# A change to a kernel

A Trainium2 kernel in Tile. Each change is traced through the code before it is run; then its result is given, and at the end why.

## The inputs

From the reference program:

~~~python
D_MODEL = 1024
BATCH = 1
SEQ = 512
DEPTH = 2
CTX_LEN = 256
GRID_W = 64
HEAD_DIM = 64
A_HEADS = 8
A_KV_HEADS = 2
A_GROUP = A_HEADS // A_KV_HEADS
A_WINDOW = 128
A_BLOCK = 128
B_HEADS = 4
NA_ROWS = 8
NA_COLS = 16
NA_QCOLS = 16
C_HEADS = 4
C_Q_RANK = 256
C_KV_RANK = 128
C_NOPE = 64
C_ROPE = 32
C_V = 64
C_BLOCK = 128
MIX_WIDTH = A_HEADS * HEAD_DIM + B_HEADS * HEAD_DIM + C_HEADS * C_V
IN_WIDTHS = (A_HEADS * HEAD_DIM, A_KV_HEADS * HEAD_DIM, A_KV_HEADS * HEAD_DIM,
             B_HEADS * HEAD_DIM, B_HEADS * HEAD_DIM, B_HEADS * HEAD_DIM,
             C_Q_RANK, C_KV_RANK, C_ROPE)
IN_WIDTH = (A_HEADS + 2 * A_KV_HEADS + 3 * B_HEADS) * HEAD_DIM + C_Q_RANK + C_KV_RANK + C_ROPE
D_FF = 4 * D_MODEL
N_MOD = 6
ROPE_BASE = 10000.0
EPS = 1e-6
NEG_INF = -1e30
kernel_name = 'hybrid_dit_parallel_head_groups'
_drawn_inputs = setup_inputs
def setup_inputs(seed: int = 0) -> dict:
    key = jax.random.key(seed)
    ks = jax.random.split(key, 19)
    def nrm(k, shape, s):
        return jax.random.normal(k, shape, jnp.float32) * s
    def gain(k, shape):
        return 1.0 + 0.1 * jax.random.normal(k, shape, jnp.float32)
    return {
        'x': nrm(ks[0], (BATCH, SEQ, D_MODEL), 1.0),
        'c': nrm(ks[1], (BATCH, D_MODEL), 1.0),
        'ctx': nrm(ks[2], (BATCH, CTX_LEN, D_MODEL), 1.0),
        'c_ctx': nrm(ks[3], (D_MODEL,), 1.0),
        'w_ada': nrm(ks[4], (DEPTH, D_MODEL, N_MOD * D_MODEL), 0.5 * D_MODEL ** -0.5),
        'b_ada': nrm(ks[5], (DEPTH, N_MOD * D_MODEL), 0.02),
        'norm1_g': gain(ks[6], (DEPTH, D_MODEL)),
        'norm2_g': gain(ks[7], (DEPTH, D_MODEL)),
        'w_in': nrm(ks[8], (DEPTH, D_MODEL, IN_WIDTH), D_MODEL ** -0.5),
        'attn_sink': nrm(ks[9], (DEPTH, A_HEADS), 0.5),
        'na_rpb': nrm(ks[10], (DEPTH, B_HEADS, 2 * NA_ROWS - 1, 2 * NA_COLS - 1), 0.2),
        'mla_q_norm_g': gain(ks[11], (DEPTH, C_Q_RANK)),
        'mla_w_uq': nrm(ks[12], (DEPTH, C_Q_RANK, C_HEADS * (C_NOPE + C_ROPE)), C_Q_RANK ** -0.5),
        'mla_kv_norm_g': gain(ks[13], (DEPTH, C_KV_RANK)),
        'mla_w_ukv': nrm(ks[14], (DEPTH, C_KV_RANK, C_HEADS * (C_NOPE + C_V)), C_KV_RANK ** -0.5),
        'w_out': nrm(ks[15], (DEPTH, MIX_WIDTH, D_MODEL), MIX_WIDTH ** -0.5),
        'w_mlp_in': nrm(ks[16], (DEPTH, D_MODEL, D_FF), D_MODEL ** -0.5),
        'w_mlp_out': nrm(ks[17], (DEPTH, D_FF, D_MODEL), D_FF ** -0.5),
        'final_norm_g': gain(ks[18], (D_MODEL,)),
    }
def setup_inputs(seed=0):
    import zlib
    import numpy as np
    out = dict(_drawn_inputs(seed))
    spreads = {}
    factors = {'norm1_g': 6.081,
     'attn_sink': 8.0,
     'na_rpb': 8.0,
     'mla_q_norm_g': 8.0,
     'mla_w_uq': 2.701,
     'mla_kv_norm_g': 8.0}
    for name, (base, spread) in spreads.items():
        noise = np.random.default_rng([zlib.crc32(name.encode()), seed]).standard_normal(out[name].shape)
        drawn = base * np.exp(spread * noise) if base else spread * noise
        out[name] = __import__('jax').numpy.asarray(drawn.astype(out[name].dtype))
    for name, factor in factors.items():
        out[name] = (out[name] * factor).astype(out[name].dtype)
    return out
~~~

## The kernel

This version passes the check below. Parts that the changes do not touch are left out, as marked.

~~~python
import numpy as np
from contextlib import ExitStack
import concourse.bass as bass
import concourse.tile as tile
from concourse import mybir
from concourse._compat import with_exitstack
F32 = mybir.dt.float32
F32R = mybir.dt.float32r
AF = mybir.ActivationFunctionType
ALU = mybir.AluOpType
AX = mybir.AxisListType
PSUM = bass.MemoryType.PSUM
DRAM = bass.MemoryType.DRAM
P = 128
D = 1024
SEQ = 512
CTX = 256
DEPTH = 2
GRID_W = 64
D_FF = 4096
KC = D // P
# ... lines 22 to 28 stand in the diff
    x_in, ctx_in, cT, w_ada, brow, g1T, g2T, w_in, sinkb, rpbx, qgT, kvgT,
    w_uq, w_ukv, w_out, w_mlp_in, w_mlp_out, fgain,
    ident_in, ropeA, ropeC, maskA_in, maskB_in, out,
):
    nc = tc.nc
    V, A, G, T = nc.vector, nc.scalar, nc.gpsimd, nc.tensor
    cp = ctx.enter_context(tc.tile_pool(name="cp", bufs=1))
    sb = ctx.enter_context(tc.tile_pool(name="sb", bufs=1))
    pp = ctx.enter_context(tc.tile_pool(name="pp", bufs=1, space=PSUM))
    dp = ctx.enter_context(tc.tile_pool(name="dp", bufs=1, space=DRAM))
    def bc(ap):
# ... lines 40 to 59 stand in the diff
        return t_
    ct = const([KC, 32], cT, "ct")
    ident = const([P], ident_in, "ident")
    xt = []
    for t in range(6):
        t_ = cp.tile([P, D], F32, name=f"x{t}")
        src = x_in[t * P:(t + 1) * P, :] if t < 4 else ctx_in[(t - 4) * P:(t - 3) * P, :]
        nc.sync.dma_start(t_, src)
        xt.append(t_)
    g1 = const([DEPTH, KC], g1T.rearrange("l p k -> p l k"), "g1")
    g2 = const([DEPTH, KC], g2T.rearrange("l p k -> p l k"), "g2")
    qg = const([DEPTH, 2], qgT.rearrange("l p k -> p l k"), "qg")
    kvg = const([DEPTH, 1], kvgT.rearrange("l p k -> p l k"), "kvg")
    sink = const([DEPTH, 8], sinkb.rearrange("l p h -> p l h"), "sink")
    nsink = cp.tile([P, DEPTH, 8], F32, name="nsink")
# ... lines 75 to 141 stand in the diff
        V.tensor_scalar(r, ss, 1.0 / n, EPS, ALU.mult, ALU.add)
        G.tensor_tensor(r, r, mhalf[:, 0:ss.shape[1]], ALU.pow)
        return r
    def norm_xn(tiles):
        ss = small(2 * len(tiles), "ss", 4)
        xn = []
        for i, t in enumerate(tiles):
            pr = (page(512, name="xn"), page(512, name="xn"))
            for h in range(2):
                A.activation(pr[h], xt[t][:, h * 512:(h + 1) * 512], AF.Square,
                             accum_out=ss[:, 2 * i + h:2 * i + h + 1])
# ... lines 153 to 161 left out
    def norm_T(groups, l, which):
        xns = [norm_xn(g) for g in groups]
        cols = mod_cols(l, which)
        ntok = P * sum(len(g) for g in groups)
        hh, hl = [], []
        for k in range(KC):
            hi = page(ntok, F32R, "hh")
            lo = page(ntok, F32R, "hl")
            off = 0
            for g, xn in zip(groups, xns):
                n = P * len(g)
                pt = ps_t()
# ... lines 174 to 180 stand in the diff
                        a_, s_ = cols(k, w)
                        V.tensor_scalar(tf[:, c0:c1], pt[:, c0:c1], a_, s_, ALU.mult, ALU.add)
                A.copy(hi[:, off:off + n], tf)
                G.tensor_tensor(lo[:, off:off + n], tf, bc(hi[:, off:off + n]), ALU.subtract)
                off += n
            hh.append(hi)
            hl.append(lo)
        return hh, hl
    def load_split(src, shape):
        raw = raw_tile(shape)
        for dst_sl, s_ in src:
            nc.sync.dma_start(raw[dst_sl], s_)
        hi = w_tile(shape, "wh")
        lo = w_tile(shape, "wl")
        A.copy(hi, raw)
        V.tensor_tensor(lo, raw, bc(hi), ALU.subtract)
        return hi, lo
    ALLP = slice(None)
    def w3(l, c0, n, k0, nk):
        return w_in[l, k0 * P:(k0 + nk) * P, c0:c0 + n].rearrange("(k p) c -> p k c", p=P)
    def feat_chunk(l, h, c0, ntok):
        hh, hl = h
        wh, wl = load_split([(ALLP, w3(l, c0, P, 0, KC))], [KC, P])
        segs = [(0, 512)] if ntok == 512 else [(0, 384), (384, 384)]
        res = []
        for s0, n in segs:
            ps = ps_d()
            for k in range(KC):
                T.matmul(ps[:, :n], wh[:, k, :], hh[k][:, s0:s0 + n], start=(k == 0), stop=False)
                T.matmul(ps[:, :n], wh[:, k, :], hl[k][:, s0:s0 + n], start=False, stop=False)
                T.matmul(ps[:, :n], wl[:, k, :], hh[k][:, s0:s0 + n], start=False, stop=(k == KC - 1))
            res.append((ps, s0, n))
        return res
# ... lines 214 to 227 stand in the diff
                continue
            nx = min(512, s0 + n) - s0
            r0, nr = s0 // GRID_W, nx // GRID_W
            dst = t_[:, 0:512].rearrange("p (b r c) -> p r b c", b=4, r=8)[:, r0:r0 + nr]
            A.activation(dst, ps[:, :nx].rearrange("p (r b c) -> p r b c", b=4, c=16), AF.Copy, scale=scale)
            if nx < n:
                A.activation(t_[:, s0 + nx:s0 + n], ps[:, nx:n], AF.Copy, scale=scale)
        return t_
    H0, H1 = slice(0, 64), slice(64, 128)
    def stack_q(t_, n):
        outs = []
        for own, oth in ((H0, H1), (H1, H0)):
            q_ = page(n, F32R, "qs")
            A.copy(q_[own], t_[own])
            V.tensor_tensor(q_[oth], t_[own], bc(q_[own]), ALU.subtract)
            outs.append(q_)
        return outs
    def dup_k(t_, n):
        outs = []
        for own, oth in ((H0, H1), (H1, H0)):
            kh = page(n, F32R, "kh")
            kl = page(n, F32R, "kl")
            A.copy(kh[own], t_[own])
            A.copy(kh[oth], t_[own])
            V.tensor_tensor(kl[own], t_[own], bc(kh[own]), ALU.subtract)
            V.tensor_copy(kl[oth], bc(kl[own]))
            outs.append((kh, kl))
        return outs
    def tok_major(t_):
        v_ = page(768, name="vtok")
        for b0, nb in ((0, 4), (4, 2)):
            pt = ps_t()
            for b in range(nb):
                T.transpose(pt[:, b * P:(b + 1) * P], t_[:, (b0 + b) * P:(b0 + b + 1) * P], ident)
            V.tensor_copy(v_[:, b0 * P:(b0 + nb) * P], pt[:, :nb * P])
        return v_
    evac_flip = [0]
    def evac_copy(dst, src):
        evac_flip[0] ^= 1
        if evac_flip[0]:
            A.copy(dst, src)
        else:
            V.tensor_copy(dst, src)
    def att_unit(rows, vap, put, sinkcols=None):
        m = [small(4, "m0", 6), small(4, "m1", 6)]
        sm = small(4, "sm", 6)
# ... lines 274 to 280 stand in the diff
                ps = ps_s()
                np_ = len(row["passes"])
                for j, (lh, rh) in enumerate(row["passes"]):
                    T.matmul(ps[:, :n], lh, rh[:, c0:c0 + n], start=(j == 0), stop=(j == np_ - 1))
                dst = p_[:, off:off + n]
                acc = m[i % 2][:, r:r + 1]
                if mask is None:
                    V.tensor_scalar(dst, ps[:, :n], 0.0, init, ALU.add, ALU.min, accum_out=acc)
                else:
                    src = ps[:, :n]
                    if len(mask.shape) == 3:
                        nb = mask.shape[1]
                        src = src.rearrange("p (b c) -> p b c", b=nb)
# ... lines 294 to 309 left out
        for r, p_ in enumerate(pts):
# ... lines 311 to 324 left out
        pv = ps_v()
        for i, kb in enumerate(order):
# ... lines 327 to 330 left out
            pt = ps_t()
            for r in range(4):
                if have[r]:
                    T.transpose(pt[:, r * P:(r + 1) * P], pts[r][:, pos[r][kb]:pos[r][kb] + P], ident)
            pT = sb.tile([P, 512], F32, tag="pT", name="pT", bufs=3)
            if qb - qa == 2:
                evac_copy(pT, pt)
            else:
                evac_copy(pT.rearrange("p (h q) -> p h q", h=2)[:, :, qa * P:qb * P],
                          pt.rearrange("p (h q) -> p h q", h=2)[:, :, qa * P:qb * P])
            for hs in range(2):
                T.matmul(pv[64 * hs:64 * hs + 64, qa * P:qb * P], vap(kb, hs),
                         pT[:, (2 * hs + qa) * P:(2 * hs + qb) * P],
                         start=(i == 0), stop=(i == len(order) - 1), tile_position=(0, 64 * hs))
        put(pv)
    def nsink_col(sinkcols, r):
        return sinkcols[1][:, r // 2, r % 2:r % 2 + 1]
    def put_split(src, hi, lo):
        A.copy(hi, src)
        V.tensor_tensor(lo, src, bc(hi), ALU.subtract)
    def w_out_part(l, OT, chunks, tiles, gates):
        for dh in range(2):
            cs = slice(dh * 512, (dh + 1) * 512)
            ws = []
            for i in range(0, len(chunks), 2):
                c = chunks[i]
                if c < 4:
                    src = [((slice(64 * h, 64 * h + 64), ALLP, ALLP),
                            w_out[l, h * 256 + c * 64:h * 256 + c * 64 + 128, cs].rearrange("(j p) n -> p j n", p=64))
                           for h in range(2)]
                else:
                    src = [(ALLP, w_out[l, c * P:(c + 2) * P, cs].rearrange("(j p) n -> p j n", p=P))]
                ws.append(load_split(src, [2, 512]))
            for t in tiles:
                ps = ps_d()
                ts_ = slice(t * P, (t + 1) * P)
                n = len(chunks)
                for i, c in enumerate(chunks):
                    wh, wl = ws[i // 2]
                    oh, ol = OT[c]
                    T.matmul(ps, oh[:, ts_], wh[:, i % 2, :], start=(i == 0), stop=False)
                    T.matmul(ps, oh[:, ts_], wl[:, i % 2, :], start=False, stop=False)
                    T.matmul(ps, ol[:, ts_], wh[:, i % 2, :], start=False, stop=(i == n - 1))
# ... lines 374 to 380 stand in the diff
    rC = cp.tile([96, 2, 512], F32, name="ropeC")
    nc.sync.dma_start(rC, ropeC)
    maskA = const([3, P], maskA_in, "maskA")
# ... lines 384 to 456 stand in the diff
            sc_ = (sink[:, l, :].rearrange("p (g j) -> p g j", g=2)[:, :, 2 * jp:2 * jp + 2],
                   nsink[:, l, :].rearrange("p (g j) -> p g j", g=2)[:, :, 2 * jp:2 * jp + 2])
            for n in range(4 if last else 6):
                rows = []
                for i, hd in enumerate(heads):
                    q_ = QA[hd][:, n * P:(n + 1) * P]
                    kh, kl = KA[i // 2]
                    segs = [(512, 256, None)]
                    if n < 4:
                        b0, b1 = max(n - 1, 0), min(n + 1, 3)
                        m0 = b0 - (n - 1)
                        segs.append((b0 * P, (b1 - b0 + 1) * P, maskA[:, m0:m0 + b1 - b0 + 1, :]))
                    rows.append(dict(passes=[(q_, kh), (q_, kl)], segs=segs))
                def put(pv, n=n, jp=jp):
# ... lines 471 to 478 stand in the diff
            hi = page(768, F32R, "cth")
            lo = page(768, F32R, "ctl")
            gcol = qg[:, l, b:b + 1] if b < 2 else kvg[:, l, 0:1]
            for t0, nt in ((0, 4), (4, 2)):
                if last and b < 2 and t0 == 4:
                    continue
                pt = ps_t()
# ... lines 486 to 492 stand in the diff
            cT_.append((hi, lo))
        R = slice(64, 96)
        krf = page(768, name="krf")
        for t0, nt in ((0, 4), (4, 2)):
            pt = ps_t()
            for i in range(nt):
                T.transpose(pt[0:32, i * P:(i + 1) * P], craw[t0 + i][:, 384:416], ident)
# ... lines 500 to 506 stand in the diff
            lo = page(n, F32R, "upl")
            if perm:
                r_ = raw.rearrange("p (h s c) -> p s h c", h=4, s=2)
                A.copy(hi.rearrange("p (s h c) -> p s h c", h=4, s=2), r_)
                V.tensor_tensor(lo.rearrange("p (s h c) -> p s h c", h=4, s=2), r_,
                                bc(hi).rearrange("p (s h c) -> p s h c", h=4, s=2), ALU.subtract)
                return hi, lo
            A.copy(hi, raw)
            V.tensor_tensor(lo, raw, bc(hi), ALU.subtract)
# ... lines 516 to 520 left out
        for tt in range(6):
            ps = ps_d()
            ts_ = slice(tt * P, (tt + 1) * P)
            o_ = ps[:, :256]
# ... lines 525 to 530 left out
        for p_ in range(2):
            QC, KCp = [], []
            kres = []
            for s0 in (0, 384):
                ps = ps_d()
                sl = slice(s0, s0 + 384)
                l0, l1 = ukv[0][:, p_ * P:(p_ + 1) * P], ukv[1][:, p_ * P:(p_ + 1) * P]
                T.matmul(ps[:, :384], l0, ckh[:, sl], start=True, stop=False)
                T.matmul(ps[:, :384], l1, ckh[:, sl], start=False, stop=False)
# ... lines 540 to 546 stand in the diff
                V.tensor_copy(kh[H0], kf[H0])
                V.tensor_tensor(kl[H0], kf[H0], bc(kh[H0]), ALU.subtract)
                A.copy(kh[R], krf[R])
                V.tensor_tensor(kl[R], krf[R], bc(kh[R]), ALU.subtract)
                KCp.append((kh, kl))
# ... lines 552 to 558 stand in the diff
                    for kc in range(2):
                        cw = slice(kc * 384 + hd * 96, kc * 384 + hd * 96 + 96)
                        T.matmul(ps[S96, :n], uq[0][:, cw], cT_[kc][0][:, sl], start=(kc == 0), stop=False)
                        T.matmul(ps[S96, :n], uq[1][:, cw], cT_[kc][0][:, sl], start=False, stop=False)
                        T.matmul(ps[S96, :n], uq[0][:, cw], cT_[kc][1][:, sl], start=False, stop=(kc == 1))
                    A.activation(qf[S96, sl], ps[S96, :n], AF.Copy, scale=cscale)
                rope(qf, S96, rC, SHUF8)
                qh, ql = page(nq, F32R, "qch"), page(nq, F32R, "qcl")
                A.copy(qh[S96], qf[S96])
# ... lines 568 to 570 left out
            for u in range(2 if last else 3):
                rows = []
                for i in range(2):
                    for n in (2 * u, 2 * u + 1):
                        qs_ = slice(n * P, (n + 1) * P)
                        qh, ql = QC[i]
                        kh, kl = KCp[i]
                        segs = [(512, 256, None)]
                        if n < 4:
                            segs.append((0, 512, None))
                        rows.append(dict(passes=[(qh[S96, qs_], kh[S96]), (ql[S96, qs_], kh[S96]),
                                                 (qh[S96, qs_], kl[S96])], segs=segs))
                def put(pv, u=u, p_=p_):
                    oh, ol = OT[6 + p_]
                    put_split(pv[:, :256], oh[:, u * 256:(u + 1) * 256], ol[:, u * 256:(u + 1) * 256])
# ... lines 586 to 639 stand in the diff
            for c in range(GS):
                f0 = (g * GS + c) * P
                wh, wl = load_split(
                    [(ALLP, w_mlp_in[l, :, f0:f0 + P].rearrange("(k p) f -> p k f", p=P))], [KC, P])
                uh = page(ntok, F32R, "uh")
                ul = page(ntok, F32R, "ul")
                for s0, n in halves:
                    sl = slice(s0, s0 + n)
                    ps = ps_d()
                    for k in range(KC):
# ... lines 650 to 656 stand in the diff
                    V.tensor_tensor(ul[:, sl], r_, bc(uh[:, sl]), ALU.subtract)
                us[g, c] = (uh, ul)
        def mlp2(g):
# ... lines 660 to 668 stand in the diff
                        [(ALLP, w_mlp_out[l, f0:f0 + 2 * P, cs].rearrange("(j p) n -> p j n", p=P))], [2, 512])
                    for cc in range(2):
                        c = c2 + cc
                        uh, ul = us[g, c]
                        for t, a_ in enumerate(acc):
                            ts_ = slice(t * P, (t + 1) * P)
                            T.matmul(a_, uh[:, ts_], wh[:, cc, :], start=(c == 0), stop=False)
                            T.matmul(a_, uh[:, ts_], wl[:, cc, :], start=False, stop=False)
                            T.matmul(a_, ul[:, ts_], wh[:, cc, :], start=False, stop=(c == GS - 1))
                for t, a_ in enumerate(acc):
                    resid(a_, t, dh, gates)
        NG = D_FF // (GS * P)
        mlp1(0)
        for g in range(NG):
# ... lines 683 to 691 stand in the diff
        for h_ in range(2):
            A.activation(o_[h_], xt[t][:, h_ * 512:(h_ + 1) * 512], AF.Square, accum_out=ss[:, h_:h_ + 1])
        s2 = small(1, "ss2", 4)
        V.tensor_tensor(s2, ss[:, 0:1], ss[:, 1:2], ALU.add)
        r = rstat(s2, D)
        for h_ in range(2):
            if t == 0:
                fg_ = page(512, name="fg")
                nc.sync.dma_start(fg_, fgain[0:1, h_ * 512:(h_ + 1) * 512].partition_broadcast(P))
# ... lines 701 to 706 left out
def _consts():
# ... lines 708 to 730 left out
    qi = (np.arange(P) % 16)[:, None]
    kj = (np.arange(P) % 16)[None, :]
    ok = [kj >= qi - 8, kj >= qi + 8, (kj >= qi - 8) & (kj <= qi + 7), kj <= qi - 9, kj <= qi + 7]
    maskB = np.stack([np.where(o, 0.0, BIG).astype(f) for o in ok], axis=1)
    return ident, ropeA, ropeC, maskA, maskB
def _layout(inp):
    f = np.float32
    L = DEPTH
    c, cc = inp["c"], inp["c_ctx"]
# ... lines 740 to 747 stand in the diff
    def colT(g, n):
        return np.ascontiguousarray(g.reshape(L, n, P).transpose(0, 2, 1))
    sinkb = np.ascontiguousarray(np.broadcast_to(inp["attn_sink"][:, None, :], (L, P, 8)))
    q = np.arange(P)
    qr, qi = q // 16, q % 16
    d3, k = np.meshgrid(np.arange(3) - 1, np.arange(P), indexing="ij")
    kr, kj = (k // 16).reshape(-1), (k % 16).reshape(-1)
    dl = d3.reshape(-1)
    dr = kr[None, :] - qr[:, None] + 7
    dc = 16 * dl[None, :] + kj[None, :] - qi[:, None] + 15
    inside = (dc >= 0) & (dc <= 30)
    rp = inp["na_rpb"]
    rpbx = np.where(inside, rp[:, :, dr, np.clip(dc, 0, 30)], f(0.0)).astype(f)
    ident, ropeA, ropeC, maskA, maskB = _consts()
    return dict(
        x=inp["x"][0], ctx=inp["ctx"][0], cT=cT, w_ada=inp["w_ada"], brow=brow,
        g1T=colT(inp["norm1_g"], KC), g2T=colT(inp["norm2_g"], KC), w_in=inp["w_in"], sinkb=sinkb,
        rpbx=np.ascontiguousarray(rpbx), qgT=colT(inp["mla_q_norm_g"], 2), kvgT=colT(inp["mla_kv_norm_g"], 1),
# ... lines 766 to 768 left out
def kernel(**inputs):
# ... lines 770 to 776 left out
    for name, a in arrs.items():
        a = np.ascontiguousarray(a)
        arrays[f"in_{name}_dram"] = a
        args.append(nc.dram_tensor(f"in_{name}_dram", a.shape, _mybir.dt.from_np(a.dtype), kind="ExternalInput").ap())
# ... lines 781 to 786 left out
~~~

## The check

Each version is built for the chip and then run in the instruction-level simulator with its race detector on. The run must end, and the outputs must be finite and agree with the reference within bounds. A version can fail by a data race, a semaphore race, a deadlock, NaN or inf, wrong values, a read of memory that it has not written, or a refusal by the build. The simulator fills memory that was never written with NaN and refuses most reads of bytes that still belong to an earlier tile. Tile gives a tile its slot at its first write; tiles of one tag take their slots in the order in which the code first writes them, while other ready work may be reordered; a deadlock over slots is found when the kernel is built.

## Change 1, to the kernel above

~~~diff
--- before.py
+++ after.py
@@ -22,7 +22,7 @@
 EPS = 1e-6
 BIG = 1e30
 HUGE = 3e38
-NPAGES = 46
+NPAGES = 34
 @with_exitstack
 def hybrid_dit_kernel(
     ctx: ExitStack, tc: tile.TileContext,
@@ -40,20 +40,26 @@
         return ap.bitcast(F32)
     def page(n, dt=F32, name="pgf"):
         return sb.tile([P, n], dt, tag="pg", name=name, bufs=NPAGES)
+    def temp(n, dt=F32, name="tmp"):
+        return sb.tile([P, n], dt, tag="tm", name=name, bufs=4)
+    def prob(n, name="prob"):
+        return sb.tile([P, n], F32, tag="pr", name=name, bufs=8)
     def raw_tile(shape):
         return sb.tile([P] + shape, F32, tag="raw", name="raw", bufs=3)
     def w_tile(shape, name):
-        return sb.tile([P] + shape, F32R, tag="w4", name=name, bufs=6)
+        return sb.tile([P] + shape, F32R, tag="w4", name=name, bufs=5)
     def small(n, tag, bufs):
         return sb.tile([P, n], F32, tag=tag, name=tag, bufs=bufs)
     def ps_d():
         return pp.tile([P, 512], F32, tag="d", name="psd", bufs=2)
     def ps_s():
-        return pp.tile([P, 512], F32, tag="s", name="pss", bufs=3)
+        return pp.tile([P, 512], F32, tag="s", name="pss", bufs=2)
     def ps_t():
         return pp.tile([P, 512], F32, tag="t", name="pst", bufs=2)
     def ps_v():
         return pp.tile([P, 512], F32, tag="v", name="psv", bufs=1)
+    def ps_a():
+        return pp.tile([P, 512], F32, tag="a", name="psa", bufs=1)
     def const(shape, src, name):
         t_ = cp.tile([P] + shape, F32, name=name)
         nc.sync.dma_start(t_, src)
@@ -75,67 +81,74 @@
     V.tensor_scalar(nsink, sink, -1.0, None, ALU.mult)
     mhalf = cp.tile([P, 16], F32, name="mhalf")
     V.memset(mhalf, -0.5)
-    ce = cp.tile([P, KC, 32], F32, name="ce")
-    A.activation(ce, ct, AF.Exp, scale=-1.0)
+    ce = temp(KC * 32, name="ce")
+    cf = ct.rearrange("p k c -> p (k c)")
+    A.activation(ce, cf, AF.Exp, scale=-1.0)
     V.tensor_scalar(ce, ce, 1.0, None, ALU.add)
     V.reciprocal(ce, ce)
-    V.tensor_tensor(ct, ct, ce, ALU.mult)
+    V.tensor_tensor(cf, cf, ce, ALU.mult)
     modT = {}
     gdram = {}
-    def ada(l, rnd):
-        ps = ps_v()
+    def ada_steps(l, m):
+        ps = ps_a()
         for k in range(KC):
-            for h in range(2):
-                raw = raw_tile([1024])
-                c0 = rnd * 2048 + h * 1024
-                nc.sync.dma_start(raw, w_ada[l, k * P:(k + 1) * P, c0:c0 + 1024])
-                for j in range(2):
-                    r0 = 32 * (2 * h + j)
-                    T.matmul(ps[r0:r0 + 32, :], ct[:, k, :], raw[:, j * 512:(j + 1) * 512],
-                             start=(k == 0), stop=(k == KC - 1), tile_position=(0, r0))
-        br = page(512, name="brow")
-        nc.sync.dma_start(br, brow[l, rnd])
-        ar = page(512, name="ar")
-        V.tensor_tensor(ar, ps, br, ALU.add)
-        pt = ps_t()
-        for q in range(4):
+            raw = raw_tile([D])
+            nc.sync.dma_start(raw, w_ada[l, k * P:(k + 1) * P, m * D:(m + 1) * D])
+            for j in range(4):
+                T.matmul(ps[32 * j:32 * j + 32, :256], ct[:, k, :], raw[:, j * 256:(j + 1) * 256],
+                         start=(k == 0), stop=(k == KC - 1), tile_position=(0, 32 * j))
+            yield
+        br = temp(256, name="brow")
+        nc.sync.dma_start(br, brow[l, m])
+        ar = temp(256, name="ar")
+        V.tensor_tensor(ar, ps[:, :256], br, ALU.add)
+        if m in (2, 5):
+            gd = dp.tile([2, D], F32, name=f"gate{l}_{m}")
+            for j in range(4):
+                nc.sync.dma_start(gd[:, j * 256:(j + 1) * 256], ar[32 * j:32 * j + 2, :])
+            gdram[l, m] = gd
+            return
+        pt = ps_a()
+        for q in range(2):
             T.transpose(pt[:, q * P:(q + 1) * P], ar[:, q * P:(q + 1) * P], ident)
-        m = cp.tile([P, 4, 4, 2], F32, name=f"mod{l}_{rnd}")
-        V.tensor_copy(m, pt.rearrange("p (q j w) -> p q j w", q=4, j=4)[:, :, :, 0:2])
-        modT[l, rnd] = m
-        if rnd == 0:
-            return
-        j0 = 0 if rnd == 1 else 2
-        gd = dp.tile([2, D], F32, name=f"gate{l}_{rnd}")
-        for jj in range(2):
-            r0 = 32 * (j0 + jj)
-            nc.sync.dma_start(gd[:, jj * 512:(jj + 1) * 512], ar[r0:r0 + 2, :])
-        gdram[l, rnd] = gd
-    def load_gate(l, rnd, nw):
+        mt = cp.tile([P, 4, 2, 2], F32, name=f"mod{l}_{m}")
+        V.tensor_copy(mt.rearrange("p j q w -> p q j w"),
+                      pt[:, :256].rearrange("p (q j w) -> p q j w", q=2, j=4)[:, :, :, 0:2])
+        modT[l, m] = mt.rearrange("p j q w -> p (j q) w")
+    def ada_all():
+        for l in range(DEPTH):
+            for m in range(6):
+                yield from ada_steps(l, m)
+                ada_done.add((l, m))
+    ada_done = set()
+    ada_it = ada_all()
+    def pump(n):
+        for _ in range(n):
+            if next(ada_it, 0) == 0:
+                return
+    def pump_until(l, m):
+        while (l, m) not in ada_done:
+            if next(ada_it, 0) == 0:
+                return
+    def load_gate(l, m, nw):
+        pump_until(l, m)
         tiles = {}
         for w in range(nw):
             for dh in range(2):
-                g_ = page(512, name="gate")
+                g_ = sb.tile([P, 512], F32, tag="gate", name="gate", bufs=4)
                 nc.sync.dma_start(
-                    g_, gdram[l, rnd][w:w + 1, dh * 512:(dh + 1) * 512].partition_broadcast(P))
+                    g_, gdram[l, m][w:w + 1, dh * 512:(dh + 1) * 512].partition_broadcast(P))
                 tiles[w, dh] = g_
         return tiles
-    amul = {}
     def mod_cols(l, which):
-        if which == 1:
-            sc, scj, sh, shj, g_ = modT[l, 0], 2, modT[l, 0], 0, g1
-        else:
-            sc, scj, sh, shj, g_ = modT[l, 2], 0, modT[l, 1], 2, g2
-        if (l, which) not in amul:
-            a_ = cp.tile([P, 2, 2, 4], F32, name=f"am{l}_{which}")
-            for w in range(2):
-                V.scalar_tensor_tensor(
-                    a_[:, w], sc[:, :, scj:scj + 2, w].rearrange("p q j -> p j q"), 1.0,
-                    g_[:, l, :].rearrange("p (j q) -> p j q", j=2), ALU.add, ALU.mult)
-            amul[l, which] = a_
-        a_ = amul[l, which]
+        m, g_ = (0, g1) if which == 1 else (3, g2)
+        pump_until(l, m + 1)
+        sh, sc = modT[l, m], modT[l, m + 1]
+        a_ = cp.tile([P, 2, KC], F32, name=f"am{l}_{which}")
+        for w in range(2):
+            V.scalar_tensor_tensor(a_[:, w], sc[:, :, w], 1.0, g_[:, l, :], ALU.add, ALU.mult)
         def cols(k, w):
-            return a_[:, w, k // 4, k % 4:k % 4 + 1], sh[:, k % 4, shj + k // 4, w:w + 1]
+            return a_[:, w, k:k + 1], sh[:, k, w:w + 1]
         return cols
     def rstat(ss, n):
         r = small(ss.shape[1], "rst", 4)
@@ -174,7 +187,7 @@
                 for i in range(len(g)):
                     T.transpose(pt[:, i * P:(i + 1) * P],
                                 xn[i][k // 4][:, (k % 4) * P:(k % 4 + 1) * P], ident)
-                tf = page(n, name="tf")
+                tf = temp(n, name="tf")
                 nx = P * sum(1 for t in g if t < 4)
                 for w, (c0, c1) in enumerate(((0, nx), (nx, n))):
                     if c1 > c0:
@@ -214,14 +227,14 @@
     SHUF16 = [i ^ 16 for i in range(32)]
     SHUF8 = [i ^ 8 for i in range(32)]
     def rope(t_, rows, tab, mask):
-        sh = page(512, name="shuf")
+        sh = temp(512, name="shuf")
         V.stream_shuffle(sh[rows], t_[rows, 0:512], mask)
         V.tensor_tensor(sh[rows], sh[rows], tab[rows, 1, :], ALU.mult)
         G.tensor_tensor(t_[rows, 0:512], t_[rows, 0:512], tab[rows, 0, :], ALU.mult)
         V.tensor_tensor(t_[rows, 0:512], t_[rows, 0:512], sh[rows], ALU.add)
     def evac_raw(res, scale, perm):
         n_all = sum(n for _, _, n in res)
-        t_ = page(n_all, name="qkraw")
+        t_ = temp(n_all, name="qkraw")
         for ps, s0, n in res:
             if not perm:
                 A.activation(t_[:, s0:s0 + n], ps[:, :n], AF.Copy, scale=scale)
@@ -274,7 +287,7 @@
         pts = []
         for r, row in enumerate(rows):
             w_ = sum(s[1] for s in row["segs"])
-            p_ = page(w_, name="prob")
+            p_ = prob(w_)
             off = 0
             init = HUGE if sinkcols is None else nsink_col(sinkcols, r)
             for i, (c0, n, mask) in enumerate(row["segs"]):
@@ -374,7 +387,7 @@
                 resid(ps, t, dh, gates)
     def resid(ps, t, dh, gates):
         cs = slice(dh * 512, (dh + 1) * 512)
-        tmp = page(512, name="tmp")
+        tmp = temp(512, name="tmp")
         V.tensor_tensor(tmp, ps, gates[0 if t < 4 else 1, dh], ALU.mult)
         G.tensor_tensor(xt[t][:, cs], xt[t][:, cs], tmp, ALU.add)
     rA = const([2, 512], ropeA, "ropeA")
@@ -384,73 +397,82 @@
     maskB = const([5, P], maskB_in, "maskB")
     for l in range(DEPTH):
         last = l == DEPTH - 1
-        if l == 0:
-            ada(l, 0)
         h = norm_T([[0, 1, 2], [3, 4, 5]], l, 1)
         hh, hl = h
         nq = SEQ if last else SEQ + CTX
         otiles = range(4) if last else range(6)
-        res = feat_chunk(l, h, 512, 768)
-        t_ = evac_raw(res, 1.0, False)
-        rope(t_, ALLP, rA, SHUF16)
-        KA = dup_k(t_, 768)
-        res = feat_chunk(l, h, 640, 768)
-        t_ = evac_raw(res, 1.0, False)
-        VA = tok_major(t_)
-        QA = {}
-        for c in (0, 2, 1, 3):
-            res = feat_chunk(l, h, c * P, nq)
-            t_ = evac_raw(res, -0.125, False)
-            rope(t_, ALLP, rA, SHUF16)
-            QA[2 * c], QA[2 * c + 1] = stack_q(t_, nq)
-        if l == 0:
-            ada(0, 1)
-            ada(0, 2)
-        QB, KB, VB = {}, {}, []
-        for p_ in range(2):
-            res = feat_chunk(l, h, 1024 + p_ * P, 768)
-            t_ = evac_raw(res, 1.0, True)
-            KB[2 * p_], KB[2 * p_ + 1] = dup_k(t_, 768)
-            res = feat_chunk(l, h, 768 + p_ * P, nq)
-            t_ = evac_raw(res, -0.125, True)
-            QB[2 * p_], QB[2 * p_ + 1] = stack_q(t_, nq)
-            res = feat_chunk(l, h, 1280 + p_ * P, 768)
-            VB.append(tok_major(evac_raw(res, 1.0, True)))
-        cps = [ps_d(), ps_d(), ps_s(), ps_s(), ps_s(), ps_v()]
-        for k0 in range(0, KC, 2):
-            wh, wl = load_split([(ALLP, w3(l, 1536, 416, k0, 2))], [2, 416])
-            for kk in range(2):
-                k = k0 + kk
-                for tt in range(6):
-                    c0 = 256 if (last and tt >= 4) else 0
-                    ts_ = slice(tt * P, (tt + 1) * P)
-                    o_ = cps[tt][:, c0:416]
-                    T.matmul(o_, hh[k][:, ts_], wh[:, kk, c0:], start=(k == 0), stop=False)
-                    T.matmul(o_, hh[k][:, ts_], wl[:, kk, c0:], start=False, stop=False)
-                    T.matmul(o_, hl[k][:, ts_], wh[:, kk, c0:], start=False, stop=(k == KC - 1))
-        craw = []
-        ssc = small(12, "ssc", 1)
-        if last:
-            V.memset(ssc, 1.0)
-        for tt in range(6):
-            c0 = 256 if (last and tt >= 4) else 0
-            t_ = page(416, name="craw")
-            evac_copy(t_[:, c0:], cps[tt][:, c0:416])
-            jk = page(256, name="junk")
-            if c0 == 0:
-                A.activation(jk, t_[:, 0:256], AF.Square, accum_out=ssc[:, tt:tt + 1])
-            A.activation(jk[:, :P], t_[:, 256:384], AF.Square, accum_out=ssc[:, 6 + tt:7 + tt])
-            craw.append(t_)
-        rq = rstat(ssc[:, 0:6], 256)
-        rk = rstat(ssc[:, 6:12], 128)
-        for tt in range(6):
-            if not (last and tt >= 4):
-                V.tensor_scalar(craw[tt][:, 0:256], craw[tt][:, 0:256], rq[:, tt:tt + 1], None, ALU.mult)
-            V.tensor_scalar(craw[tt][:, 256:384], craw[tt][:, 256:384], rk[:, tt:tt + 1], None, ALU.mult)
         OT = {}
         def new_ot(c):
             OT[c] = (page(nq, F32R, "oth"), page(nq, F32R, "otl"))
-        for jp in range(2):
+        QB, KB, VB = {}, {}, {}
+        def proj_B(p_):
+            t_ = evac_raw(feat_chunk(l, h, 1024 + p_ * P, 768), 1.0, True)
+            KB[2 * p_], KB[2 * p_ + 1] = dup_k(t_, 768)
+            pump(npump)
+            t_ = evac_raw(feat_chunk(l, h, 768 + p_ * P, nq), -0.125, True)
+            QB[2 * p_], QB[2 * p_ + 1] = stack_q(t_, nq)
+            pump(npump)
+            VB[p_] = tok_major(evac_raw(feat_chunk(l, h, 1280 + p_ * P, 768), 1.0, True))
+            pump(npump)
+        def att_B(p_):
+            new_ot(4 + p_)
+            bias = []
+            for i in range(2):
+                rp = temp(384, name="rpb")
+                nc.sync.dma_start(rp, rpbx[l, 2 * p_ + i])
+                b_ = page(640, name="bias").rearrange("p (b c) -> p b c", b=5)
+                rp3 = rp.rearrange("p (b c) -> p b c", b=3)
+                V.scalar_tensor_tensor(b_[:, 1:4], rp3, -1.0, maskB[:, 1:4], ALU.mult, ALU.add)
+                for e in (0, 4):
+                    V.scalar_tensor_tensor(b_[:, e], rp3[:, 1], -1.0, maskB[:, e], ALU.mult, ALU.add)
+                bias.append(b_)
+            for u in range(2 if last else 3):
+                rows = []
+                for i in range(2):
+                    for n in (2 * u, 2 * u + 1):
+                        q_ = QB[2 * p_ + i][:, n * P:(n + 1) * P]
+                        kh, kl = KB[2 * p_ + i]
+                        segs = [(512, 256, None)]
+                        if n < 4:
+                            b0, b1 = max(n - 1, 0), min(n + 1, 3)
+                            if n == 0:
+                                mk = bias[i][:, 0:4:3]
+                            elif n == 3:
+                                mk = bias[i][:, 1:5:3]
+                            else:
+                                mk = bias[i][:, 1:4]
+                            segs.append((b0 * P, (b1 - b0 + 1) * P, mk))
+                        rows.append(dict(passes=[(q_, kh), (q_, kl)], segs=segs))
+                def put(pv, u=u, p_=p_):
+                    oh, ol = OT[4 + p_]
+                    if u == 2:
+                        put_split(pv[:, :256], oh[:, 512:768], ol[:, 512:768])
+                        return
+                    src = pv[:, :256].rearrange("p (b r c) -> p b r c", b=2, r=8)
+                    for bb in range(2):
+                        dh_ = oh[:, 0:512].rearrange("p (r b c) -> p b r c", b=4, c=16)[:, 2 * u + bb]
+                        dl_ = ol[:, 0:512].rearrange("p (r b c) -> p b r c", b=4, c=16)[:, 2 * u + bb]
+                        put_split(src[:, bb], dh_, dl_)
+                att_unit(rows, lambda kb, hs: VB[p_][:, kb * P + 64 * hs:kb * P + 64 * hs + 64], put)
+        QA = {}
+        def proj_AK():
+            res = feat_chunk(l, h, 512, 768)
+            t_ = evac_raw(res, 1.0, False)
+            rope(t_, ALLP, rA, SHUF16)
+            KA.extend(dup_k(t_, 768))
+            pump(npump)
+            res = feat_chunk(l, h, 640, 768)
+            t_ = evac_raw(res, 1.0, False)
+            VA.append(tok_major(t_))
+            pump(npump)
+        def proj_AQ(jp):
+            for c in (jp, jp + 2):
+                res = feat_chunk(l, h, c * P, nq)
+                t_ = evac_raw(res, -0.125, False)
+                rope(t_, ALLP, rA, SHUF16)
+                QA[2 * c], QA[2 * c + 1] = stack_q(t_, nq)
+                pump(npump)
+        def att_A(jp):
             for j in (2 * jp, 2 * jp + 1):
                 new_ot(j)
             heads = [2 * jp, 2 * jp + 1, 4 + 2 * jp, 5 + 2 * jp]
@@ -471,8 +493,51 @@
                     for jj in range(2):
                         oh, ol = OT[2 * jp + jj]
                         put_split(pv[:, jj * P:(jj + 1) * P], oh[:, n * P:(n + 1) * P], ol[:, n * P:(n + 1) * P])
-                att_unit(rows, lambda kb, hs: VA[:, kb * P + 64 * hs:kb * P + 64 * hs + 64], put, sc_)
-        gates = load_gate(l, 1, 1 if last else 2)
+                att_unit(rows, lambda kb, hs: VA[0][:, kb * P + 64 * hs:kb * P + 64 * hs + 64], put, sc_)
+        KA, VA = [], []
+        npump = 2
+        proj_B(0)
+        att_B(0)
+        proj_B(1)
+        att_B(1)
+        proj_AK()
+        proj_AQ(0)
+        att_A(0)
+        gates = load_gate(l, 2, 1 if last else 2)
+        w_out_part(l, OT, [4, 5], otiles, gates)
+        proj_AQ(1)
+        att_A(1)
+        cps = [ps_d(), ps_d(), ps_s(), ps_s(), ps_t(), ps_t()]
+        for k0 in range(0, KC, 2):
+            wh, wl = load_split([(ALLP, w3(l, 1536, 416, k0, 2))], [2, 416])
+            for kk in range(2):
+                k = k0 + kk
+                for tt in range(6):
+                    c0 = 256 if (last and tt >= 4) else 0
+                    ts_ = slice(tt * P, (tt + 1) * P)
+                    o_ = cps[tt][:, c0:416]
+                    T.matmul(o_, hh[k][:, ts_], wh[:, kk, c0:], start=(k == 0), stop=False)
+                    T.matmul(o_, hh[k][:, ts_], wl[:, kk, c0:], start=False, stop=False)
+                    T.matmul(o_, hl[k][:, ts_], wh[:, kk, c0:], start=False, stop=(k == KC - 1))
+        craw = []
+        ssc = small(12, "ssc", 1)
+        if last:
+            V.memset(ssc, 1.0)
+        for tt in range(6):
+            c0 = 256 if (last and tt >= 4) else 0
+            t_ = page(416, name="craw")
+            evac_copy(t_[:, c0:], cps[tt][:, c0:416])
+            jk = temp(256, name="junk")
+            if c0 == 0:
+                A.activation(jk, t_[:, 0:256], AF.Square, accum_out=ssc[:, tt:tt + 1])
+            A.activation(jk[:, :P], t_[:, 256:384], AF.Square, accum_out=ssc[:, 6 + tt:7 + tt])
+            craw.append(t_)
+        rq = rstat(ssc[:, 0:6], 256)
+        rk = rstat(ssc[:, 6:12], 128)
+        for tt in range(6):
+            if not (last and tt >= 4):
+                V.tensor_scalar(craw[tt][:, 0:256], craw[tt][:, 0:256], rq[:, tt:tt + 1], None, ALU.mult)
+            V.tensor_scalar(craw[tt][:, 256:384], craw[tt][:, 256:384], rk[:, tt:tt + 1], None, ALU.mult)
         w_out_part(l, OT, [0, 1, 2, 3], otiles, gates)
         cT_ = []
         for b in range(3):
@@ -486,7 +551,7 @@
                 for i in range(nt):
                     T.transpose(pt[:, i * P:(i + 1) * P], craw[t0 + i][:, b * P:(b + 1) * P], ident)
                 sl = slice(t0 * P, (t0 + nt) * P)
-                tf = page(nt * P, name="tf")
+                tf = temp(nt * P, name="tf")
                 V.tensor_scalar(tf, pt[:, :nt * P], gcol, None, ALU.mult)
                 A.copy(hi[:, sl], tf)
                 G.tensor_tensor(lo[:, sl], tf, bc(hi[:, sl]), ALU.subtract)
@@ -500,7 +565,7 @@
             A.copy(krf[R, t0 * P:(t0 + nt) * P], pt[0:32, :nt * P])
         rope(krf, R, rC, SHUF8)
         def page_split(src, n, perm=False):
-            raw = page(n, name="upraw")
+            raw = temp(n, name="upraw")
             nc.sync.dma_start(raw, src) if len(src.shape) == 2 else nc.sync.dma_start(
                 raw.rearrange("p (k c) -> p k c", k=src.shape[1]), src)
             hi = page(n, F32R, "uph")
@@ -540,7 +605,7 @@
                 T.matmul(ps[:, :384], l0, ckl[:, sl], start=False, stop=True)
                 kres.append((ps, sl))
             for i in range(2):
-                kf = page(768, name="kf")
+                kf = temp(768, name="kf")
                 for ps, sl in kres:
                     A.copy(kf[H0, sl], ps[64 * i:64 * i + 64, :384])
                 kh, kl = page(768, F32R, "kch"), page(768, F32R, "kcl")
@@ -552,7 +617,7 @@
             S96 = slice(0, 96)
             for i in range(2):
                 hd = 2 * p_ + i
-                qf = page(nq, name="qf")
+                qf = temp(nq, name="qf")
                 for s0, n in qsegs:
                     ps = ps_d()
                     sl = slice(s0, s0 + n)
@@ -586,54 +651,13 @@
                 att_unit(rows, lambda kb, hs: VC[kb // 3][:, (kb % 3) * 256 + (2 * p_ + hs) * 64:
                                                           (kb % 3) * 256 + (2 * p_ + hs) * 64 + 64], put)
         w_out_part(l, OT, [6, 7], otiles, gates)
-        for p_ in range(2):
-            new_ot(4 + p_)
-            bias = []
-            for i in range(2):
-                rp = page(384, name="rpb")
-                nc.sync.dma_start(rp, rpbx[l, 2 * p_ + i])
-                b_ = page(640, name="bias").rearrange("p (b c) -> p b c", b=5)
-                rp3 = rp.rearrange("p (b c) -> p b c", b=3)
-                V.scalar_tensor_tensor(b_[:, 1:4], rp3, -1.0, maskB[:, 1:4], ALU.mult, ALU.add)
-                for e in (0, 4):
-                    V.scalar_tensor_tensor(b_[:, e], rp3[:, 1], -1.0, maskB[:, e], ALU.mult, ALU.add)
-                bias.append(b_)
-            for u in range(2 if last else 3):
-                rows = []
-                for i in range(2):
-                    for n in (2 * u, 2 * u + 1):
-                        q_ = QB[2 * p_ + i][:, n * P:(n + 1) * P]
-                        kh, kl = KB[2 * p_ + i]
-                        segs = [(512, 256, None)]
-                        if n < 4:
-                            b0, b1 = max(n - 1, 0), min(n + 1, 3)
-                            if n == 0:
-                                mk = bias[i][:, 0:4:3]
-                            elif n == 3:
-                                mk = bias[i][:, 1:5:3]
-                            else:
-                                mk = bias[i][:, 1:4]
-                            segs.append((b0 * P, (b1 - b0 + 1) * P, mk))
-                        rows.append(dict(passes=[(q_, kh), (q_, kl)], segs=segs))
-                def put(pv, u=u, p_=p_):
-                    oh, ol = OT[4 + p_]
-                    if u == 2:
-                        put_split(pv[:, :256], oh[:, 512:768], ol[:, 512:768])
-                        return
-                    src = pv[:, :256].rearrange("p (b r c) -> p b r c", b=2, r=8)
-                    for bb in range(2):
-                        dh_ = oh[:, 0:512].rearrange("p (r b c) -> p b r c", b=4, c=16)[:, 2 * u + bb]
-                        dl_ = ol[:, 0:512].rearrange("p (r b c) -> p b r c", b=4, c=16)[:, 2 * u + bb]
-                        put_split(src[:, bb], dh_, dl_)
-                att_unit(rows, lambda kb, hs: VB[p_][:, kb * P + 64 * hs:kb * P + 64 * hs + 64], put)
-        w_out_part(l, OT, [4, 5], otiles, gates)
         groups = [[0, 1], [2, 3]] if last else [[0, 1, 2], [3, 4, 5]]
         hh, hl = norm_T(groups, l, 2)
         ntok = 512 if last else 768
         halves = [(0, ntok // 2), (ntok // 2, ntok // 2)]
         if last:
             halves = [(0, 512)]
-        gates = load_gate(l, 2, 1 if last else 2)
+        gates = load_gate(l, 5, 1 if last else 2)
         GS = 4
         us = {}
         def mlp1(g):
@@ -650,7 +674,7 @@
                         T.matmul(ps[:, :n], wh[:, k, :], hh[k][:, sl], start=(k == 0), stop=False)
                         T.matmul(ps[:, :n], wh[:, k, :], hl[k][:, sl], start=False, stop=False)
                         T.matmul(ps[:, :n], wl[:, k, :], hh[k][:, sl], start=False, stop=(k == KC - 1))
-                    r_ = page(n, name="relu")
+                    r_ = prob(n, name="relu")
                     A.activation(r_, ps[:, :n], AF.Relu)
                     A.activation(uh[:, sl], r_, AF.Square)
                     G.tensor_tensor(r_, r_, r_, ALU.mult)
@@ -660,9 +684,9 @@
             for dh in range(2):
                 cs = slice(dh * 512, (dh + 1) * 512)
                 if last:
-                    acc = [ps_s(), ps_s(), ps_s(), ps_v()]
+                    acc = [ps_s(), ps_s(), ps_v(), ps_a()]
                 else:
-                    acc = [ps_s(), ps_s(), ps_s(), ps_t(), ps_t(), ps_v()]
+                    acc = [ps_s(), ps_s(), ps_v(), ps_a(), ps_t(), ps_t()]
                 for c2 in range(0, GS, 2):
                     f0 = (g * GS + c2) * P
                     wh, wl = load_split(
@@ -683,9 +707,6 @@
             if g + 1 < NG:
                 mlp1(g + 1)
             mlp2(g)
-        if not last:
-            for rnd in range(3):
-                ada(l + 1, rnd)
     for t in range(4):
         ss = small(2, "ss", 4)
         o_ = [page(512, name="of"), page(512, name="of")]
@@ -740,8 +761,8 @@
     cT = np.zeros((P, KC, 32), f)
     cT[:, :, 0] = c.reshape(KC, P).T
     cT[:, :, 1] = cc.reshape(KC, P).T
-    brow = np.zeros((L, 3, P, 512), f)
-    bb = inp["b_ada"].reshape(L, 3, 4, 512)
+    brow = np.zeros((L, 6, P, 256), f)
+    bb = inp["b_ada"].reshape(L, 6, 4, 256)
     for j in range(4):
         brow[:, :, 32 * j] = bb[:, :, j]
         brow[:, :, 32 * j + 1] = bb[:, :, j]
~~~

### Trace

1. The hunks, in order.
- `NPAGES` 46 → 34 (tag "pg").
- New tags "tm" (4 slots) and "pr" (8); "w4" 6 → 5; PSUM "s" 3 → 2; new PSUM tag "a" with `bufs=1`.
- `ce` moves to "tm". `ada` becomes the generator `ada_steps(l, m)` on `ps_a()`, driven by `pump` and `pump_until`. Gates get tag "gate" (4 slots). `modT` is re-indexed by `m`.
- `tf`, `shuf`, `qkraw`, `tmp` move to "tm", `prob` to "pr".
- The layer body is reordered B, A, C, with `pump(npump)` between projections; `cps` uses d, d, s, s, t, t.
- `tf`, `upraw`, `kf`, `qf` move to "tm"; the old B block is removed; `load_gate(l, 5, ...)`.
- `relu` moves to "pr"; `acc` in `mlp2` now contains `ps_a()`.
- The trailing `ada(l + 1, rnd)` loop is removed; `brow` becomes `(L, 6, P, 256)`.

2. PSUM space: d 2 + s 2 + t 2 + v 1 + a 1 = 8 banks. It fits exactly.

3. SBUF, in bytes per partition. pg 34×3072 = 104448; tm 4×3072 = 12288; pr 8×3072 = 24576; raw 3×4096 = 12288; w4 5×4096 = 20480; gate 4×2048 = 8192; pT 6144; `xt` 24576; `ct`, `ident`, `rA`, `rC`, `maskA`, `maskB` 13824. The sum is 226816. The printed small tiles, counted at 32 bytes or more each, add about 2176, giving 228992. The Trainium skill, "SBUF — State Buffer", gives 224 KiB active (229376) and about 208 KiB (212992) once the descriptor scratch is reserved. The same sum for the passing version is about 226176, above 212992, so the lower figure is not the limit that binds this kernel. Against 229376 the margin is 384 bytes. Lines 153 to 161 and 294 to 324 are left out and may hold more small tags, so the total cannot be closed.

4. Layout of `ada_steps`. The matmul writes `ps[32 * j:32 * j + 32, :256]`, so row `32j + w`, column `c` holds feature `256j + c`. `brow[:, :, 32 * j] = bb[:, :, j]` with `bb` shaped `(L, 6, 4, 256)` matches. Do four `start=True` matmuls in one bank clear each other's bits? The Trainium skill, "PSUM — Partial Sum Buffer", states that the zero region is bank × written quadrants, that groups in different quadrants are independent, and that column tiles may share a bank. Each `j` owns one quadrant and all use row tile 0. After the transpose, `pt[p, 128q + 32j + w]` is feature `256j + 128q + p`, so chunk `k = 2j + q`, which `"p j q w -> p (j q) w"` produces. For `k = 5`: `j = 2`, `q = 1`, feature `640 + p`, as required. `m` 0/1/2 and 3/4/5 are shift, scale, gate as in the old rounds. The second `pt = ps_a()` needs only `V.tensor_tensor(ar, ps[:, :256], br, ALU.add)` to release the slot, and that comes before it.

5. Generator positions. A bare `yield` returns `None`, and `None == 0` is false, so the pumps run on. Call number `n`, from 1, issues step `k = (n-1) % 8` of block `(n-1) // 8`. `ada_done.add((l, m))` executes only inside the call that resumes after `k = 7`, and that call continues into the next block up to its first `yield`.
- `pump_until(0, 1)`: ends at call 17, which issues (0,2), `k = 0`.
- `proj_B` twice 12 calls, `proj_AK` 4, `proj_AQ(0)` 4: call 37, block (0,4), `k = 4`. `load_gate(0, 2, 2)` finds (0,2) done.
- `proj_AQ(1)` 4 calls: call 41 finishes (0,4) and issues (0,5), `k = 0`. `norm_T(groups, 0, 2)` finds (0,4) done.
- `load_gate(0, 5, 2)`: ends at call 49, which writes `gdram[0, 5]`, then enters `ada_steps(1, 0)`, takes `ps = ps_a()` and issues the four `k = 0` matmuls.
During attention no other code takes tag "a", so the open groups there are harmless.

6. Who holds the one "a" slot when `mlp2(0)` runs? The tile of (1,0) has its first write at call 49, so it owns the slot. Its remaining accesses, `k = 1..7` and the add into `ar`, are traced only at `pump_until(1, 1)` inside layer 1's `norm_T`; no `pump` stands in `mlp1` or the printed `mlp2`. Layer 0 takes `acc = [ps_s(), ps_s(), ps_v(), ps_a(), ps_t(), ps_t()]`, and `T.matmul(a_, uh[:, ts_], wh[:, cc, :], start=(c == 0), stop=False)` for `t = 3` must wait for that release.

7. Can the scheduler pull `k = 1..7` forward? Each needs `raw = raw_tile([D])`, tag "raw". Tiles of one tag are first written in code order, so the `k = 1` raw follows every raw of layer 0's MLP: 32 in `mlp1` and 8×2×2 = 32 in `mlp2`. An MLP raw is released only by `A.copy(hi, raw)` and `V.tensor_tensor(lo, raw, bc(hi), ALU.subtract)`, which need "w4" slots. In `mlp2(0)`, `dh = 0`: `c2 = 0` takes two "w4" slots and `c2 = 2` two more. All four are read by matmuls into `acc[3]`, so none is released. `dh = 1`, `c2 = 0` gets the fifth slot for `wh`; its `wl` has none, and its raw stays held. Two further raws load and stay held too, which fills all three slots. The cycle is: `acc[3]` → release of the (1,0) tile → `k = 1` raw → MLP raws → "w4" slots → matmuls into `acc[3]`. It rests on slot order alone and holds on every schedule.

8. The 34 pages, peak by peak. `norm_T`: 12 `xn` + 16 = 28. `att_B(1)`: `h` 16, OT 4, KB 4, QB 2, VB 1, `bias` 2 = 29. `att_A(0)`: 16 + OT[4,5] 4 + KA 4 + VA 1 + QA 4 + OT[0,1] 4 = 33. `att_A(1)`: also 33, after `w_out_part` frees OT[4,5]. `craw`: 16 + 8 + 6 = 30. MLP: 16 + two groups of 8 = 32. None exceeds 34; part of the C block is left out.

9. Remaining places. `proj_AQ(0)` fills QA 0, 1, 4, 5, the `heads` of `att_A(0)`; `jp = 1` fills 2, 3, 6, 7. `KA` and `VA` are rebound before `proj_AK` each layer. `w_out_part` with four chunks holds four "w4" tiles of five. The (l,2) gates, at most four, have their last read in `w_out_part(l, OT, [6, 7], ...)`, ahead of the (l,5) loads. `cps` takes both slots of d, s and t, and its evacuations need no PSUM slot. `rope` holds two "tm" tiles of four. `G.tensor_tensor` still touches SBUF tiles only.

10. Weighing. The values, indices and bank counts close. The SBUF total stands just under the active size on the printed lines, with an unseen remainder, so a refusal for space is possible but not shown. The cycle of steps 6 and 7 is certain: the overshoot of `pump_until(0, 5)` leaves the only "a" bank open across layer 0's MLP, which needs it. The build should report a deadlock over slots before any simulation starts.

Verdict before the run: it deadlocks (chance of passing: 3 in 100).

### Result

The version was refused by the build.

~~~text
ValueError: Not enough space for pool "sb" with 185.125 kb per partition, max_allocated=0 in MemoryType.SB. There was 184.21875 kb per partition left
  Pool allocated at kernel.py:36
  line 805, in kernel: hybrid_dit_kernel(tc, *args)
~~~

## Trying a fix

The message says that pool "sb" wants 185.125 kb per partition and 184.21875 kb is left: 928 bytes over. The printed tags give pg 104448, tm 12288, pr 24576, raw 12288, w4 20480, gate 8192 and pT 6144, or 188416 bytes; the other 1152 are small tiles. The new "tm" tag set it off: `bufs=4` buys four slots of 3072 bytes, while printed code holds two at most (`br` with `ar`, `qf` with `shuf`). Three slots free 3072 bytes; pages peak at 33 of 34, so "pg" is the poorer place. Steps 6 and 7 remain: `pump_until(0, 5)` enters (1,0) and leaves its "a" tile open over `mlp2`. A `yield` after `ada_done.add((l, m))` stops the generator at a finished block.

~~~diff
--- before.py
+++ after.py
@@ -42,5 +42,5 @@
         return sb.tile([P, n], dt, tag="pg", name=name, bufs=NPAGES)
     def temp(n, dt=F32, name="tmp"):
-        return sb.tile([P, n], dt, tag="tm", name=name, bufs=4)
+        return sb.tile([P, n], dt, tag="tm", name=name, bufs=3)
     def prob(n, name="prob"):
         return sb.tile([P, n], F32, tag="pr", name=name, bufs=8)
@@ -121,4 +121,5 @@
                 yield from ada_steps(l, m)
                 ada_done.add((l, m))
+                yield
     ada_done = set()
     ada_it = ada_all()
~~~

The pool falls to 182.125 kb, under 184.21875. Each block now takes nine calls. Layer 0 stands at call 42, inside (0,4), before its second `norm_T`; the pumps end at 45 and 54, both block ends. Layer 1 stands at 96 and ends at 99 and 108. Tag "a" is thus free in both MLPs. Left-out lines may hold more "tm" tiles or pages, and the simulator has not yet checked the values; both risks look small. Chance of passing: 87 in 100.

The patched version passed the check.

The run confirms that the patched version fits and builds without a deadlock over slots; it did not run on a chip. The patch cures the space fault and keeps the change, giving up one "tm" slot. `NPAGES = 33` would free the same 3072 bytes. The byte counts do not show that the "tm" tag alone set the fault off: twelve page slots became four "tm" and eight "pr" slots of the same size. On the printed lines the net growth of 2816 bytes is the 8192 of "gate" less 4096 from "w4", 1024 from `ce` and 256 from the `mod` tiles; a slot of "tm" is only one place to save. That all 1152 remaining bytes are small tiles rests partly on left-out lines. The `yield` delays the next block's first step; no run tested it alone or showed the deadlock.

## Why change 1 failed

The rule comes from the message: all tags of pool "sb" together must fit in what the other pools and the builder's reserve leave. Printed `cp` tiles take 39552 bytes, so the whole budget is likely about 228192, below the 229376 active bytes that the Trainium skill, "SBUF — State Buffer", gives. The kernel before the change was protected by a total of about 226176.

On a chip. The build refuses this version, so no program exists and nothing reaches a chip.

The trace in hindsight. Step 3 summed correctly (228992 against 226176) but chose the wrong limit: "Against 229376 the margin is 384 bytes." Having ruled out 212992, it assumed that the whole active size is open to pools. The kernel before the change proved only that about 226176 fits; the change went 2816 beyond that, so any reserve above 384 bytes refuses it. The unseen tags that the step pointed to likely add only 128; the limit decided.

Step 10 then ranked wrongly: "The build should report a deadlock over slots before any simulation starts." The build stopped at pool space and reported no deadlock. A near-full total should have weighed against a later fault, however certain.

Steps 5 to 8 recount correctly (calls 17, 37, 41, 49; peak 33 pages). Their cycle is likely real, but no run shows it: the failing version was refused for space, and the patched version ends the generator's calls at a finished block.

To carry over. When a change re-divides SBUF among tags, compare the byte total with the largest total known to build, not with the 224 KiB active size: here the pools likely had about 228192 bytes. A larger total than the one known to build may still fit, but that build does not prove it. A refusal for pool space came before any deadlock over slots could be reported.
